# A change to a kernel

A Trainium2 kernel in raw Bass for eight cores. Each change is traced through the code before it is run; then its result is given, and at the end why.

## The inputs

From the reference program:

~~~python
D_MODEL = 1024
BATCH = 1
SEQ = 16384
DEPTH = 1
HEAD_DIM = 64
ATTN_GROUPS = ((128, 1), (512, 4), (2048, 16))
HEADS_PER_GROUP = 4
N_ATTN_HEADS = HEADS_PER_GROUP * len(ATTN_GROUPS)
ATTN_WIDTH = N_ATTN_HEADS * HEAD_DIM
ATTN_OUT_WIDTH = HEADS_PER_GROUP * HEAD_DIM
POOL_WINDOWS = (2, 4, 8, 16)
POOL_GROUP_WIDTH = D_MODEL // 16
POOL_WIDTH = POOL_GROUP_WIDTH * len(POOL_WINDOWS)
N_BRANCHES = 2
IN_WIDTH = 3 * ATTN_WIDTH + POOL_WIDTH + N_BRANCHES * D_MODEL
FFN_HIDDEN = -(-8 * D_MODEL // (3 * 256)) * 256
ROPE_THETA = 10000.0
EPS = 1e-6
NEG_INF = -1e30
kernel_name = "hybrid_dilated_attn_pool_gated_swiglu"
def setup_inputs(seed: int = 0) -> dict:
    key = jax.random.key(seed)
    ks = jax.random.split(key, 13)
    f32 = jnp.float32
    def w(k, shape, fan_in):
        return jax.random.normal(k, shape, f32) * (fan_in ** -0.5)
    def gain(k, n):
        return 1.0 + 0.1 * jax.random.normal(k, (DEPTH, n), f32)
    return {
        "x": jax.random.normal(ks[0], (BATCH, SEQ, D_MODEL), f32),
        "g_pre_mix": gain(ks[1], D_MODEL),
        "w_in": w(ks[2], (DEPTH, D_MODEL, IN_WIDTH), D_MODEL),
        "w_pool_mix": w(ks[3], (DEPTH, len(POOL_WINDOWS), POOL_GROUP_WIDTH, POOL_GROUP_WIDTH), POOL_GROUP_WIDTH),
        "pool_scale": gain(ks[4], POOL_WIDTH),
        "w_proj_attn": w(ks[5], (DEPTH, ATTN_OUT_WIDTH, D_MODEL), ATTN_OUT_WIDTH),
        "w_proj_pool": w(ks[6], (DEPTH, POOL_WIDTH, D_MODEL), POOL_WIDTH),
        "w_out": w(ks[7], (DEPTH, D_MODEL, D_MODEL), D_MODEL),
        "g_post_mix": gain(ks[8], D_MODEL),
        "g_pre_ffn": gain(ks[9], D_MODEL),
        "w_gate_up": w(ks[10], (DEPTH, D_MODEL, 2 * FFN_HIDDEN), D_MODEL),
        "w_down": w(ks[11], (DEPTH, FFN_HIDDEN, D_MODEL), FFN_HIDDEN),
        "g_post_ffn": gain(ks[12], D_MODEL),
    }
~~~

## The kernel

This version passes the check below. Parts that the changes do not touch are left out, as marked.

~~~python
import numpy as np
import concourse.bass as bass
import concourse.mybir as mybir
from concourse.bass_utils import run_bass_kernel_spmd
F32 = mybir.dt.float32
BF16 = mybir.dt.bfloat16
AF = mybir.ActivationFunctionType
ALU = mybir.AluOpType
NCORES = 8
S = 16384
D = 1024
T = S // NCORES
NT = T // 128
HT = 2048
FF = 2816
NJ = FF // 128
EPS = 1e-6
KB = 1024
# ... lines 19 to 32 left out
    def wait(self, *evs):
        for ev in evs:
            if ev is None:
                continue
            if isinstance(ev, (list, tuple)):
                self.wait(*ev)
                continue
            key = id(ev.sem)
            if self.seen.get(key, 0) >= ev.val:
                continue
            self.seen[key] = ev.val
            sem, val = ev.sem, ev.val
            self.meta.append(("wait", id(sem), val))
            self.ops.append(lambda e, sem=sem, val=val: e.wait_ge(sem, val))
    def op(self, fn, waits=(), signal=True):
        self.wait(*waits)
        if signal:
            self.count += 1
            sem, val = self.sem, self.count
            self.meta.append(("inc", id(sem), 1))
            self.ops.append(lambda e, fn=fn, sem=sem: fn(e).then_inc(sem, 1))
            return Ev(sem, val)
        self.ops.append(lambda e, fn=fn: fn(e))
        return None
    def last(self):
        return Ev(self.sem, self.count) if self.count else None
    def dma(self, out, in_, dsem, waits=(), **kw):
        self.wait(*waits)
        dsem.count += 16
        sem = dsem.sem
        self.meta.append(("inc", id(sem), 16))
        self.ops.append(lambda e, out=out, in_=in_, sem=sem, kw=kw: e.dma_start(out=out, in_=in_, **kw).then_inc(sem, 16))
        return Ev(sem, dsem.count)
# ... lines 66 to 76 left out
        self.sp = Eng("sync")
# ... lines 78 to 81 left out
            e.sem = self.new_sem("p_" + e.name)
# ... lines 83 to 88 left out
    def dsem(self, name):
        return DSem(self.new_sem(name))
    def sb(self, name, shape, dtype, off):
        esz = 2 if dtype == BF16 else 4
        n = 1
        for s_ in shape[1:]:
            n *= s_
        assert off % 32 == 0, (name, off)
        assert off + n * esz <= ARENA_BYTES, (name, off, n * esz)
        self.nsb += 1
        return self.nc.alloc_sbuf_tensor_at("%s_%d" % (name, self.nsb), list(shape), dtype, offset=ARENA_BASE + off)
    def barrier(self):
        evs = [e.last() for e in self.cengs]
        for e in self.engs:
            e.wait(*evs)
# ... lines 104 to 153 left out
class Ring:
    def __init__(self, items):
        self.items = list(items)
        self.free = [None] * len(self.items)
        self.i = 0
    def get(self):
        k = self.i % len(self.items)
        self.i += 1
        return k, self.items[k], self.free[k]
    def release(self, k, ev):
        self.free[k] = ev
def build_program(taps=(), stop_after=None):
    nc = bass.Bass("TRN2", target_bir_lowering=False)
    def din(name, shape, dt=F32):
        return nc.dram_tensor(name, list(shape), dt, kind="ExternalInput").ap()
    xh = din("xh", [HT, D])
    xo = din("xo", [T, D])
# ... lines 171 to 174 left out
    wg_d = din("wg", [8, 128, 2, 8, 128])
# ... lines 176 to 179 left out
    wout_d = din("wout", [128, 8, D])
    wgu_d = din("wgu", [NJ, 128, 2, 8, 128])
    wdn_d = din("wdn", [128, NJ, D])
    gpre_d = din("gpre", [128, 8])
    gffn_d = din("gffn", [128, 8])
    gpost_d = din("gpost", [128, D])
    gfin_d = din("gfin", [128, D])
# ... lines 187 to 194 left out
    out_d = nc.dram_tensor("out", [T, D], F32, kind="ExternalOutput").ap()
    x1s_d = nc.dram_tensor("x1s", [T, D], F32, kind="Internal").ap()
# ... lines 197 to 199 left out
    P = Prog(nc)
    pe, act, dve, pool, sp = P.pe, P.act, P.dve, P.pool, P.sp
    d_tap = P.dsem("d_tap")
    def tap(name, ap):
        if name not in tap_d:
            return
        P.barrier()
        nd = len(tap_d[name].shape)
        idx = tuple(slice(None) for _ in range(nd))
        evt = sp.dma(tap_d[name][idx], ap, d_tap)
        for e_ in P.engs:
            e_.wait(evt)
    def finish():
        P.barrier()
        P.run()
        pscm.__exit__(None, None, None)
        return nc
    pscm = nc.psum_tensor("ps", [128, 8, 512], F32)
    ps = pscm.__enter__()
    bank_free = [None] * 8
# ... lines 220 to 236 left out
    rsA = P.sb("rsA", [128, 48], F32, take(192))
# ... lines 238 to 242 left out
    R_HT = take(32 * KB)
    R_K = take(35328)
    R_Q = take(24 * KB)
    R_V = take(69 * 4 * 66 * 2)
    R_W = take(24 * KB)
    R_WS = take(8 * KB)
    R_ST = take(17 * KB)
    R_ZT = take(8 * KB)
    R_YP = take(8 * KB)
    R_PT = take(4 * KB)
    assert o <= ARENA_BYTES, o
    hT = P.sb("hT", [128, 8, 2048], BF16, R_HT)
# ... lines 255 to 279 left out
    def pq_add(group, out, in_, waits=()):
# ... lines 281 to 285 left out
    def pq_issue(n=1):
        for _ in range(n):
# ... lines 288 to 290 left out
            pq_ev[group] = pool.dma(out, in_, pq_sem[group], waits=list(waits))
# ... lines 292 to 309 left out
    for g in range(4):
        c, hf = g // 2, g % 2
        pq_add("wmix", wmixb[64 * hf:64 * hf + 64, c, 64 * hf:64 * hf + 64], wmix_d[g, :, :], waits=[ev_ms4])
    pe.wait(pq_need("ident"))
    ss_col = [0]
    rstd_mode = {"act": False}
    def rstd_chain(ev_ss, col):
        if rstd_mode["act"]:
            e1 = act.op(lambda e: e.activation(out=msA[:, col:col + 1], in_=ssA[:, col:col + 1], func=AF.Sqrt, scale=1.0 / D, bias=EPS), waits=[ev_ss])
            return dve.op(lambda e: e.reciprocal(out=rsA[:, col:col + 1], in_=msA[:, col:col + 1]), waits=[e1])
        e1 = pool.op(lambda e: e.tensor_scalar(out=msA[:, col:col + 1], in0=ssA[:, col:col + 1], scalar1=1.0 / D, scalar2=EPS,
                                               op0=ALU.mult, op1=ALU.add), waits=[ev_ss])
        e2 = pool.op(lambda e: e.tensor_tensor(out=rsA[:, col:col + 1], in0=msA[:, col:col + 1], in1=nhalf[:, :], op=ALU.pow), waits=[e1])
        return e2
# ... lines 324 to 330 left out
    def sq_accum(in_ap, col, waits, jl=None, st=None):
        jl = junks if jl is None else jl
        st = junk_st if st is None else st
        k = st["i"] % 2
        st["i"] += 1
        ev = act.op(lambda e: e.activation(out=jl[k][:, :], in_=in_ap, func=AF.Square, accum_out=ssA[:, col:col + 1]),
                    waits=list(waits) + [st["ev"][k]])
        st["ev"][k] = ev
        return ev
    d_x = [P.dsem("d_x%d" % i) for i in range(NXB_MAX)]
# ... lines 341 to 345 left out
    def pa_stage2(pd):
        (xin, xb, col, ev_rs, gvec, dst, dst_col, b2, n) = pd
        if n % 2 == 0 or pa_state.get("all_act"):
            ev_xs = act.op(lambda e: e.activation(out=xsb[b2][:, :], in_=xin[:, :], func=AF.Copy, scale=rsA[:, col:col + 1]),
                           waits=[ev_rs, xsb_free[b2]])
        else:
            ev_xs = dve.op(lambda e: e.tensor_scalar(out=xsb[b2][:, :], in0=xin[:, :], scalar1=rsA[:, col:col + 1], scalar2=None, op0=ALU.mult),
                           waits=[ev_rs, xsb_free[b2]])
        xst_free[xb] = ev_xs
        k_, bank, fr = tr_ring.get()
        psb = ps[:, bank, :].bitcast(BF16).rearrange("p (k t) -> p k t", k=8)
        pe.wait(ev_xs, fr, bank_free[bank])
        ev_tr = None
        for k in range(8):
            ev_tr = pe.op(lambda e, k=k: e.transpose(out=psb[:, k, :], in_=xsb[b2][:, k * 128:(k + 1) * 128], identity=ident[:, :]),
                          signal=(k == 7))
        xsb_free[b2] = ev_tr
        ev_ev = dve.op(lambda e: e.tensor_tensor(out=dst[:, :, dst_col:dst_col + 128], in0=psb,
                                                 in1=gvec[:, :].unsqueeze(2).to_broadcast([128, 8, 128]), op=ALU.mult), waits=[ev_tr])
        tr_ring.release(k_, ev_ev)
        bank_free[bank] = ev_ev
        return ev_ev
    def pa_issue_load(src_rows, idx):
        xb = idx % pa_nxb[0]
        return sp.dma(xst[xb][:, :], src_rows, d_x[xb], waits=[xst_free[xb]])
    def norm_transpose_tile(ev_ld, gvec, dst, dst_col, idx):
        xb = idx % pa_nxb[0]
        xin = xst[xb]
        col = ss_col[0] % 48
        ss_col[0] += 1
        ev_sq = sq_accum(xin[:, :], col, [ev_ld])
        ev_rs = rstd_chain(ev_sq, col)
# ... lines 378 to 385 left out
    def phase_a(src, ntiles, gvec, dst, between=None, pq_from=0, nxb=NXB, lag=1):
# ... lines 387 to 403 left out
    def proj_fm(wfn, rhsfn, n, extra_waits=()):
        k_, bank, fr = pj_ring.get()
        pe.wait(fr, bank_free[bank], *extra_waits)
        ev = None
        for k in range(8):
            ev = pe.op(lambda e, k=k: e.matmul(ps[:, bank, 0:n], lhsT=wfn(k), rhs=rhsfn(k), start=(k == 0), stop=(k == 7)),
                       signal=(k == 7))
# ... lines 411 to 418 left out
    d_cs = [P.dsem("d_cs%d" % i) for i in range(2)]
    cs_free = [None, None]
    cs_i = [0]
    def load_tables(col0, n=512):
        b = cs_i[0] % 2
        cs_i[0] += 1
        sp.dma(cs[b][0][:, 0:n], cos_d[:, col0:col0 + n], d_cs[b], waits=[cs_free[b]])
        ev = sp.dma(cs[b][1][:, 0:n], sin_d[:, col0:col0 + n], d_cs[b])
# ... lines 427 to 443 left out
    def rope_finish(pd):
        (ub, n, bankA, kA, evA, ev_qb, csb, ev_cs, dst, users) = pd
        kB, bankB, frB = pj_ring.get()
        ev_rot = pe.op(lambda e: e.matmul(ps[:, bankB, 0:n], lhsT=rotm[:, :], rhs=qb_t[ub][:, 0:n], start=True, stop=True),
                       waits=[ev_qb, frB, bank_free[bankB]])
        rope_state["qb_free"][ub] = ev_rot
        ev_t1 = dve.op(lambda e: e.tensor_tensor(out=t1_t[ub][:, 0:n], in0=ps[:, bankA, 0:n], in1=cs[csb][0][:, 0:n], op=ALU.mult),
                       waits=[evA, ev_cs, rope_state["t1_free"][ub]])
        ev_t2 = dve.op(lambda e: e.tensor_tensor(out=t2_t[ub][:, 0:n], in0=ps[:, bankB, 0:n], in1=cs[csb][1][:, 0:n], op=ALU.mult),
                       waits=[ev_rot, rope_state["t2_free"][ub]])
        pj_ring.release(kA, ev_t1)
        bank_free[bankA] = ev_t1
        pj_ring.release(kB, ev_t2)
        bank_free[bankB] = ev_t2
        if isinstance(dst, tuple):
# ... lines 459 to 461 left out
            ev_o = pool.op(lambda e: e.tensor_tensor(out=dst_ap, in0=i0, in1=i1, op=ALU.add), waits=[ev_t1, ev_t2])
        else:
            ev_o = pool.op(lambda e: e.tensor_tensor(out=dst, in0=t1_t[ub][:, 0:n], in1=t2_t[ub][:, 0:n], op=ALU.add), waits=[ev_t1, ev_t2])
# ... lines 465 to 468 left out
    def rope_unit(wfn, rhsfn, n, csb, ev_cs, dst, users, extra_waits=()):
        u = rope_state["u"]
        rope_state["u"] += 1
        ub = u % 2
        kA, bankA, evA = proj_fm(wfn, rhsfn, n, extra_waits)
        if rope_state.get("qb_dve"):
            ev_qb = dve.op(lambda e: e.tensor_copy(out=qb_t[ub][:, 0:n], in_=ps[:, bankA, 0:n]), waits=[evA, rope_state["qb_free"][ub]])
        else:
            ev_qb = act.op(lambda e: e.activation(out=qb_t[ub][:, 0:n], in_=ps[:, bankA, 0:n], func=AF.Copy),
                           waits=[evA, rope_state["qb_free"][ub]])
# ... lines 479 to 491 left out
    pe.wait(dve.last())
    vflip = [0]
    def v_block(wv_tile, g, tok_ap_fn, blk, extra_waits=(), evac=None):
        k_, bank, fr = pj_ring.get()
        pe.wait(fr, bank_free[bank], *extra_waits)
        ev = None
        for k in range(8):
            ev = pe.op(lambda e, k=k: e.matmul(ps[:, bank, 0:256], lhsT=tok_ap_fn(k), rhs=wv_tile[:, g, k, :], start=(k == 0), stop=(k == 7)),
                       signal=(k == 7))
        src = ps[:, bank, 0:256].rearrange("p (h d) -> p h d", h=4)
        vflip[0] += 1
        if evac == "act" or (evac is None and vflip[0] % 2):
            ev2 = act.op(lambda e: e.activation(out=vA[:, blk, :, 0:64], in_=src, func=AF.Copy), waits=[ev])
# ... lines 505 to 507 left out
        bank_free[bank] = ev2
# ... lines 509 to 544 left out
        items.append(it_rope(lambda k, pr=pr: wqk[:, 6 + pr, k, :], lambda k: hTh[:, k, 1920:2048], 128, kT[0][:, pr, 0:128], lambda: [pq_need("wk0")]))
    items.append(it_endblk())
    items.append(lambda: v_block(wvr, 0, lambda k: hTh[:, k, 1920:2048], blk_idx(0, 0, 0), extra_waits=[pq_need("wv")], evac="dve"))
    for rho in range(4):
        items.append(lambda rho=rho: v_block(wvr, 1, lambda k, rho=rho: hTh[:, k, 1536 + rho:2048:4], blk_idx(1, rho, 0), extra_waits=[pq_need("wv")], evac="dve"))
    for r in range(16):
        items.append(lambda r=r: v_block(wvr, 2, lambda k, r=r: hTh[:, k, r:2048:16], blk_idx(2, r, 0), extra_waits=[pq_need("wv")], evac="dve"))
# ... lines 552 to 567 left out
    phase_a(xo, NT, gpre, hT, between=between)
# ... lines 569 to 573 left out
    P.barrier()
# ... lines 575 to 586 left out
    P.barrier()
    ev_ones = dve.op(lambda e: e.memset(vA[:, 0:48, :, 64:66], 1.0))
    X = P.sb("X", [128, 2, 2064], F32, R_W)
    ev_uhc = []
    for c in range(2):
        ev_uhc.append(dve.op(lambda e, c=c: e.tensor_copy(out=X[:, c, 0:16], in_=uh[:, c, :])))
# ... lines 593 to 599 left out
    Y = P.sb("Y", [128, 2064], F32, R_ST)
    Z = P.sb("Z", [128, 2064], F32, R_ST + 8256)
    zT = P.sb("zT", [128, 2, 2048], BF16, R_ZT)
    ypool = P.sb("ypool", [128, 2, 2048], BF16, R_YP)
    L = 2064
    pev = [ev_X] + ev_uhc
    engs2 = [dve, pool]
    for c in range(2):
        eng = engs2[c]
        e1 = eng.op(lambda e, c=c: e.tensor_tensor(out=Y[:, 1:L], in0=X[:, c, 1:L], in1=X[:, c, 0:L - 1], op=ALU.add), waits=pev)
        if c == 0:
            e2 = eng.op(lambda e: e.tensor_tensor(out=Z[64:128, 3:L], in0=Y[64:128, 3:L], in1=Y[64:128, 1:L - 2], op=ALU.add), waits=[e1])
            fin = [(0, 64, Y), (64, 128, Z)]
            elast = e2
        else:
            e2 = eng.op(lambda e: e.tensor_tensor(out=Z[:, 3:L], in0=Y[:, 3:L], in1=Y[:, 1:L - 2], op=ALU.add), waits=[e1])
            e3 = eng.op(lambda e: e.tensor_tensor(out=Y[:, 7:L], in0=Z[:, 7:L], in1=Z[:, 3:L - 4], op=ALU.add), waits=[e2])
            e4 = eng.op(lambda e: e.tensor_tensor(out=Z[64:128, 15:L], in0=Y[64:128, 15:L], in1=Y[64:128, 7:L - 8], op=ALU.add), waits=[e3])
# ... lines 618 to 620 left out
        for (p0, p1, Sx) in fin:
# ... lines 622 to 638 left out
    for c in range(2):
        for b in range(4):
            k_, bank, fr = pj_ring.get()
            ev = pe.op(lambda e, c=c, b=b, bank=bank: e.matmul(ps[:, bank, 0:512], lhsT=wmixb[:, c, :], rhs=zT[:, c, b * 512:(b + 1) * 512], start=True, stop=True),
                       waits=[fr, bank_free[bank], pq_need("wmix")] + ev_z)
            ev2 = act.op(lambda e, c=c, b=b, bank=bank: e.activation(out=ypool[:, c, b * 512:(b + 1) * 512], in_=ps[:, bank, 0:512], func=AF.Copy,
                                                                      scale=pscale[:, c:c + 1]), waits=[ev])
            pj_ring.release(k_, ev2)
            bank_free[bank] = ev2
    P.barrier()
# ... lines 649 to 683 left out
    dve.wait(pq_need("masks"))
    def att_finish(pd):
        (g, s_, h, ub, ev_mc, ev_mp) = pd
        ko, bankO, frO = o_ring.get()
        pe.wait(frO, bank_free[bankO], ev_mc, ev_mp)
        ev = None
        for slot in range(4):
# ... lines 691 to 701 left out
        if g == 0:
            ev2 = act.op(lambda e: e.activation(out=dst, in_=src, func=AF.Copy), waits=[ev])
            acc_g0_ev[0] = ev2
        else:
            ev2 = dve.op(lambda e: e.tensor_tensor(out=dst, in0=src, in1=dst, op=ALU.add), waits=[ev, acc_g0_ev[0]])
        o_ring.release(ko, ev2)
        bank_free[bankO] = ev2
        return ev2
    att_u = 0
    for g in range(3):
        for s_ in range(4):
            for h in range(4):
                ub = att_u % 3
                att_u += 1
                pr, hf = h // 2, h % 2
                p0 = 64 * hf
                ks, (bC, bP), frS = s_ring.get()
                pe.wait(frS, bank_free[bC], bank_free[bP])
                evs = None
                for slot in range(4):
                    qs = qcols(g, s_, slot)
                    kc, _ = kcols(g, s_, slot, False)
                    kp, _ = kcols(g, s_, slot, True)
                    pe.op(lambda e, slot=slot, qs=qs, kc=kc, g=g, p0=p0, pr=pr, bC=bC: e.matmul(ps[:, bC, slot * 128:(slot + 1) * 128], lhsT=kT[g][p0:p0 + 64, pr, kc],
                                                                      rhs=qT[p0:p0 + 64, 2 * g + pr, qs], start=True, stop=True), signal=False)
                    evs = pe.op(lambda e, slot=slot, qs=qs, kp=kp, g=g, p0=p0, pr=pr, bP=bP: e.matmul(ps[:, bP, slot * 128:(slot + 1) * 128], lhsT=kT[g][p0:p0 + 64, pr, kp],
                                                                            rhs=qT[p0:p0 + 64, 2 * g + pr, qs], start=True, stop=True), signal=(slot == 3))
                ev_ec = act.op(lambda e, ub=ub, bC=bC: e.activation(out=PTc[ub][:, :], in_=ps[:, bC, :], func=AF.Exp, scale=0.125),
                               waits=[evs, pt_free[ub]])
                ev_ep = act.op(lambda e, ub=ub, bP=bP: e.activation(out=PTp[ub][:, :], in_=ps[:, bP, :], func=AF.Exp, scale=0.125))
                s_ring.release(ks, ev_ep)
                bank_free[bC] = ev_ep
                bank_free[bP] = ev_ep
                mp = MH if g == 2 else (MHP if (g == 1 or s_ == 0) else MP)
                ev_mc = dve.op(lambda e, ub=ub: e.tensor_tensor(out=PTc[ub][:, :], in0=PTc[ub][:, :], in1=masks[:, MC, :], op=ALU.mult), waits=[ev_ec])
                ev_mp = dve.op(lambda e, ub=ub, mp=mp: e.tensor_tensor(out=PTp[ub][:, :], in0=PTp[ub][:, :], in1=masks[:, mp, :], op=ALU.mult), waits=[ev_ep])
                att_q.append((g, s_, h, ub, ev_mc, ev_mp))
# ... lines 739 to 742 left out
    P.barrier()
    tap("hT", hT[:, :, :])
    tap("qT", qT[:, :, :])
    tap("kT0", kT[0][:, :, :])
    tap("kT1", kT[1][:, :, :])
    tap("kT2", kT[2][:, :, :])
    tap("vA", vA[:, :, :, :])
    tap("acc", acc[0:65, :, :])
    tap("ypool", ypool[:, :, :])
    if stop_after == "attn":
        return finish()
    wpa = P.sb("wpa", [128, 2, D], BF16, R_V)
    selb = P.sb("selb", [64, 2, 128], BF16, R_PT + 256)
    oT2 = P.sb("oT2", [128, 2, 2048], BF16, R_Q + 16 * KB)
    wpp = P.sb("wpp", [128, 2, D], BF16, R_V + 8 * KB)
    wgs = [P.sb("wgs%d" % i, [128, 2, 8, 128], BF16, R_V + 12 * KB + i * 4 * KB) for i in range(2)]
    d_wm2 = P.dsem("d_wm2")
    pool.dma(wpa[:, :, :], wpa_d[:, :, :], d_wm2)
    pool.dma(selb[:, :, :], sel_d[:, :, :], d_wm2)
    ev_wp = pool.dma(wpp[:, :, :], wpp_d[:, :, :], d_wm2)
    d_wg = [P.dsem("d_wg%d" % i) for i in range(2)]
    ev_wg_next = pool.dma(wgs[0][:, :, :, :], wg_d[0], d_wg[0])
    oT = P.sb("oT", [128, 4, 2048], BF16, R_Q)
    lnrow1 = P.sb("lnrow", [128, 2048], F32, R_ST)
    rrow = [P.sb("rrow0", [128, 2048], F32, R_ST + 8 * KB)] + \
           [P.sb("rrow%d" % (i + 1), [128, 2048], F32, R_K + i * 8 * KB) for i in range(3)]
    hirow = [P.sb("hirow%d" % i, [128, 2048], BF16, R_K + 24 * KB + i * 4 * KB) for i in range(2)]
    lorow = [P.sb("lorow0", [128, 2048], BF16, R_V + 4 * KB), P.sb("lorow1", [128, 2048], BF16, R_V + 28 * KB)]
# ... lines 771 to 777 left out
    def norm_rows(h):
        hb = h % 2
        ev_ln = act.op(lambda e: e.activation(out=lnrow1[64:65, :], in_=acc[64:65, h, :], func=AF.Ln), waits=[ex_prev[0]])
        ev_ex = act.op(lambda e: e.activation(out=rrow[h][64:65, :], in_=lnrow1[64:65, :], func=AF.Exp, scale=-1.0), waits=[ev_ln])
# ... lines 782 to 786 left out
    def norm_apply(h):
# ... lines 788 to 790 left out
        for b in range(4):
            k_, bank, fr = pj_ring.get()
            pe.op(lambda e, b=b, bank=bank: e.matmul(ps[0:64, bank, 0:512], lhsT=onesb[64:65, 0:64], rhs=hirow[hb][64:65, b * 512:(b + 1) * 512],
                                                     start=True, stop=False), waits=[fr, bank_free[bank], ev_hi, ev_lo, ev_ob], signal=False)
            ev = pe.op(lambda e, b=b, bank=bank: e.matmul(ps[0:64, bank, 0:512], lhsT=onesb[64:65, 0:64], rhs=lorow[hb][64:65, b * 512:(b + 1) * 512],
                                                          start=False, stop=True))
            ev2 = dve.op(lambda e, b=b, bank=bank: e.tensor_tensor(out=oT[0:64, h, b * 512:(b + 1) * 512], in0=ps[0:64, bank, 0:512],
                                                                   in1=acc[0:64, h, b * 512:(b + 1) * 512], op=ALU.mult), waits=[ev])
            pj_ring.release(k_, ev2)
            bank_free[bank] = ev2
            evu = ev
            oT_ev[(h, b)] = ev2
        row_free[hb] = evu
    def norm_pack(p_):
        if True:
            for b in range(4):
                k_, bank, fr = pj_ring.get()
                pe.op(lambda e, b=b, bank=bank: e.matmul(ps[:, bank, 0:512], lhsT=selb[0:64, 0, :], rhs=oT[0:64, 2 * p_, b * 512:(b + 1) * 512],
                                                         start=True, stop=False),
                      waits=[fr, bank_free[bank], ev_wp, oT_ev[(2 * p_, b)], oT_ev[(2 * p_ + 1, b)]], signal=False)
                ev = pe.op(lambda e, b=b, bank=bank: e.matmul(ps[:, bank, 0:512], lhsT=selb[0:64, 1, :], rhs=oT[0:64, 2 * p_ + 1, b * 512:(b + 1) * 512],
                                                              start=False, stop=True))
                ev2 = dve.op(lambda e, b=b, bank=bank: e.tensor_copy(out=oT2[:, p_, b * 512:(b + 1) * 512], in_=ps[:, bank, 0:512]), waits=[ev])
                pj_ring.release(k_, ev2)
                bank_free[bank] = ev2
    norm_rows(0)
    norm_rows(1)
    norm_apply(0)
    norm_rows(2)
    norm_apply(1)
    norm_rows(3)
    norm_pack(0)
    norm_apply(2)
    norm_apply(3)
    norm_pack(1)
    P.barrier()
# ... lines 827 to 968 stand in the diff
        ev_ev = dve.op(lambda e: e.tensor_tensor(out=hT[:, :, i * 128:(i + 1) * 128], in0=psb, in1=gffn[:, :].unsqueeze(2).to_broadcast([128, 8, 128]), op=ALU.mult),
# ... lines 970 to 1075 stand in the diff
    P.run()
    pscm.__exit__(None, None, None)
    return nc
def _rope_tables():
    half = 32
    inv_freq = 10000.0 ** (-(np.arange(half, dtype=np.float64) * 2.0 / 64.0))
    pos = np.arange(-HT, S, dtype=np.float64)
    ang = pos[:, None] * inv_freq[None, :]
    cos = np.cos(ang).astype(np.float32)
    sin = np.sin(ang).astype(np.float32)
    d = np.arange(128) % 64
    i = d % 32
    sgn = np.where(d < 32, -1.0, 1.0).astype(np.float32)
    C = np.ascontiguousarray(cos[:, i].T)
    Sn = np.ascontiguousarray((sin[:, i] * sgn[None, :]).T)
    return C, Sn
_PROG_CACHE = {}
def _host_inputs(x, g_pre_mix, w_in, w_pool_mix, pool_scale, w_proj_attn, w_proj_pool, w_out,
                 g_post_mix, g_pre_ffn, w_gate_up, w_down, g_post_ffn):
    f = np.float32
    x = np.asarray(x, f).reshape(S, D)
    w_in = np.asarray(w_in, f)[0]
    def chunks(wcols, n):
        nc_ = wcols.shape[1] // n
        return np.ascontiguousarray(wcols.reshape(8, 128, nc_, n).transpose(2, 1, 0, 3))
    wq = chunks(w_in[:, 0:768], 128)
    wk = chunks(w_in[:, 768:1536], 128)
    wv = chunks(w_in[:, 1536:2304], 256)
    wu = chunks(w_in[:, 2304:2560], 128)
    wga = chunks(w_in[:, 2560:3584], 128)
    wgp = chunks(w_in[:, 3584:4608], 128)
    wg = np.ascontiguousarray(np.stack([wga, wgp], axis=2))
    wmix = np.ascontiguousarray(np.asarray(w_pool_mix, f)[0])
    wpa = np.ascontiguousarray(np.asarray(w_proj_attn, f)[0].reshape(2, 128, D).transpose(1, 0, 2))
    sel = np.zeros((64, 2, 128), f)
    sel[np.arange(64), 0, np.arange(64)] = 1.0
    sel[np.arange(64), 1, np.arange(64) + 64] = 1.0
    wpp = np.ascontiguousarray(np.asarray(w_proj_pool, f)[0].reshape(2, 128, D).transpose(1, 0, 2))
    wout = np.ascontiguousarray(np.asarray(w_out, f)[0].reshape(8, 128, D).transpose(1, 0, 2))
    wgu_full = np.asarray(w_gate_up, f)[0]
    wa = chunks(wgu_full[:, 0:FF], 128)
    wb = chunks(wgu_full[:, FF:2 * FF], 128)
    wgu = np.ascontiguousarray(np.stack([wa, wb], axis=2))
    wdn = np.ascontiguousarray(np.asarray(w_down, f)[0].reshape(NJ, 128, D).transpose(1, 0, 2))
# ... lines 1120 to 1123 left out
    gpost = np.ascontiguousarray(np.broadcast_to(np.asarray(g_post_mix, f)[0][None, :], (128, D)))
    gfin = np.ascontiguousarray(np.broadcast_to(np.asarray(g_post_ffn, f)[0][None, :], (128, D)))
# ... lines 1126 to 1139 left out
    common = dict(wq=wq, wk=wk, wv=wv, wu=wu, wg=wg, wmix=wmix, wpa=wpa, sel=sel, wpp=wpp, wout=wout, wgu=wgu, wdn=wdn,
                  gpre=gpre, gffn=gffn, gpost=gpost, gfin=gfin, pscale=pscale, invw=invw, ident=ident, rotm=rotm)
    in_maps = []
    for c in range(NCORES):
# ... lines 1144 to 1149 left out
        xo = x[c * T:(c + 1) * T]
        xh_ = x[c * T - HT:c * T] if c > 0 else np.zeros((HT, D), f)
# ... lines 1152 to 1155 left out
        m.update(xh=np.ascontiguousarray(xh_), xo=np.ascontiguousarray(xo), masks=masks, invc=invc,
                 cost=np.ascontiguousarray(C[:, c * T:c * T + HT + T]), sint=np.ascontiguousarray(Sn[:, c * T:c * T + HT + T]))
        in_maps.append(m)
    return in_maps
def kernel(x, g_pre_mix, w_in, w_pool_mix, pool_scale, w_proj_attn, w_proj_pool, w_out,
# ... lines 1161 to 1166 left out
    return out.reshape(1, S, D)
~~~

## The check

Each version is built for the chip and then run in the instruction-level simulator with its race detector on. The run must end, and the outputs must be finite and agree with the reference within bounds. A version can fail by a data race, a semaphore race, a deadlock, NaN or inf, wrong values, a read of memory that it has not written, or a refusal by the build. The simulator fills memory that was never written with NaN and refuses most reads of bytes that still belong to an earlier tile.

## Change 1, to the kernel above

~~~diff
--- before.py
+++ after.py
@@ -827,142 +827,143 @@
     tap("oT", oT[0:64, :, :])
     if stop_after == "norm":
         return finish()
-    mT = P.sb("mT", [128, 8, 2048], BF16, R_K)
+    mT = [P.sb("mT%d" % i, [128, 8, 1024], BF16, R_K + i * 16 * KB) for i in range(2)]
+    wgs.append(P.sb("wgs2", [128, 2, 8, 128], BF16, R_V + 4 * KB))
+    d_wg.append(P.dsem("d_wg2"))
     sga = [P.sb("sga%d" % i, [128, 512], F32, R_V + 20 * KB + i * 2 * KB) for i in range(2)]
     sgp = [P.sb("sgp%d" % i, [128, 512], F32, R_V + 24 * KB + i * 2 * KB) for i in range(2)]
-    m1 = [P.sb("m1_%d" % i, [128, 512], F32, R_ST + i * 2 * KB) for i in range(2)]
-    m2 = [P.sb("m2_%d" % i, [128, 512], F32, R_ST + 4 * KB + i * 2 * KB) for i in range(2)]
+    m1 = [P.sb("m1_%d" % i, [128, 512], F32, R_V + 28 * KB + i * 2 * KB) for i in range(2)]
+    m2 = [P.sb("m2_%d" % i, [128, 512], F32, R_Q + 8 * KB + i * 2 * KB) for i in range(2)]
     wout = P.sb("wout", [128, 8, D], BF16, R_W)
     gpost = P.sb("gpost", [128, D], F32, R_W + 16 * KB)
-    wg_free = [None, None]
-    d_wo = P.dsem("d_wo")
-    mring = Ring([(0, 1, 2, 3), (4, 5, 6, 7)])
-    sg_free = [None, None]
-    m_free = [None, None]
-    mu = 0
-    for c in range(8):
-        wb = c % 2
-        ev_wg = ev_wg_next
-        if c + 1 < 8:
-            ev_wg_next = pool.dma(wgs[(c + 1) % 2][:, :, :, :], wg_d[c + 1], d_wg[(c + 1) % 2], waits=[wg_free[(c + 1) % 2]])
-        if c == 1:
-            for k in range(8):
-                ev_wo = pool.dma(wout[:, k, :], wout_d[:, k, :], d_wo)
-            ev_gp = sp.dma(gpost[:, :], gpost_d[:, :], P.dsem("d_gpost"))
-        for b in range(4):
-            ub = mu % 2
-            mu += 1
-            km, (b1, b2, b3, b4), frm = mring.get()
-            tok = slice(b * 512, (b + 1) * 512)
-            pe.wait(frm, bank_free[b1], bank_free[b2], bank_free[b3], bank_free[b4], ev_wg, ev_wp)
-            for k in range(8):
-                e1 = pe.op(lambda e, k=k, wb=wb, b1=b1, tok=tok: e.matmul(ps[:, b1, :], lhsT=wgs[wb][:, 0, k, :], rhs=hT[:, k, tok], start=(k == 0), stop=(k == 7)),
-                           signal=(k == 7))
-            for k in range(8):
-                e2 = pe.op(lambda e, k=k, wb=wb, b2=b2, tok=tok: e.matmul(ps[:, b2, :], lhsT=wgs[wb][:, 1, k, :], rhs=hT[:, k, tok], start=(k == 0), stop=(k == 7)),
-                           signal=(k == 7))
-            for p_ in range(2):
-                e3 = pe.op(lambda e, p_=p_, c=c, b3=b3, tok=tok: e.matmul(ps[:, b3, :], lhsT=wpa[:, p_, c * 128:(c + 1) * 128], rhs=oT2[:, p_, tok],
-                                                                          start=(p_ == 0), stop=(p_ == 1)), signal=(p_ == 1))
-            for j in range(2):
-                e4 = pe.op(lambda e, j=j, c=c, b4=b4, tok=tok: e.matmul(ps[:, b4, :], lhsT=wpp[:, j, c * 128:(c + 1) * 128], rhs=ypool[:, j, tok],
-                                                                        start=(j == 0), stop=(j == 1)), signal=(j == 1))
-            if b == 3:
-                wg_free[wb] = e2
-            ea = act.op(lambda e, ub=ub, b1=b1: e.activation(out=sga[ub][:, :], in_=ps[:, b1, :], func=AF.Sigmoid), waits=[e1, sg_free[ub]])
-            eb = act.op(lambda e, ub=ub, b2=b2: e.activation(out=sgp[ub][:, :], in_=ps[:, b2, :], func=AF.Sigmoid), waits=[e2])
-            em1 = dve.op(lambda e, ub=ub, b3=b3: e.tensor_tensor(out=m1[ub][:, :], in0=ps[:, b3, :], in1=sga[ub][:, :], op=ALU.mult), waits=[ea, e3, m_free[ub]])
-            em2 = dve.op(lambda e, ub=ub, b4=b4: e.tensor_tensor(out=m2[ub][:, :], in0=ps[:, b4, :], in1=sgp[ub][:, :], op=ALU.mult), waits=[eb, e4])
-            sg_free[ub] = em2
-            mring.release(km, em2)
-            for bb in (b1, b2, b3, b4):
-                bank_free[bb] = em2
-            eo = pool.op(lambda e, ub=ub, c=c, tok=tok: e.tensor_tensor(out=mT[:, c, tok], in0=m1[ub][:, :], in1=m2[ub][:, :], op=ALU.add), waits=[em1, em2])
-            m_free[ub] = eo
-    P.barrier()
-    tap("mT", mT[:, :, :])
-    if stop_after == "merge":
-        return finish()
-    wdn = P.sb("wdn", [128, NJ, D], BF16, R_Q + 10 * KB)
-    assert R_Q + 54 * KB <= R_W and R_K + 44 * KB <= R_Q + 10 * KB
     gfin = P.sb("gfin", [128, D], F32, R_W + 20 * KB)
     xin = [P.sb("xin%d" % i, [128, D], F32, R_ST + i * 4 * KB) for i in range(4)]
     x1b = [P.sb("x1b0", [128, D], F32, R_PT), P.sb("x1b1", [128, D], F32, R_WS), P.sb("x1b2", [128, D], F32, R_WS + 4 * KB)]
-    tb = [P.sb("tb%d" % i, [128, D], F32, R_ZT + i * 4 * KB) for i in range(2)] + [P.sb("tb2", [128, D], F32, R_Q + 54 * KB)]
-    assert R_Q + 58 * KB <= R_W
-    xs2 = [P.sb("xs2_%d" % i, [128, D], BF16, R_YP + i * 2 * KB) for i in range(2)]
-    junks2 = [P.sb("junk2_%d" % i, [128, D], BF16, R_YP + 4 * KB + i * 2 * KB) for i in range(2)]
+    tb = [P.sb("tb%d" % i, [128, D], F32, R_ZT + i * 4 * KB) for i in range(2)]
+    xs2 = [P.sb("xs2_%d" % i, [128, D], BF16, R_Q + i * 2 * KB) for i in range(2)]
+    junks2 = [P.sb("junk2_%d" % i, [128, D], BF16, R_Q + 4 * KB + i * 2 * KB) for i in range(2)]
     junk_st2 = {"i": 0, "ev": [None, None]}
+    ffT = [P.sb("ffT%d" % j, [128, 1024], BF16, R_Q + 16 * KB + j * 2 * KB) for j in range(NJ - 1)]
+    ffT.append(P.sb("ffT%d" % (NJ - 1), [128, 1024], BF16, R_YP + 4 * KB))
+    assert R_Q + 16 * KB + (NJ - 1) * 2 * KB <= R_W
+    sa = [P.sb("sa%d" % i, [128, 512], F32, R_YP + i * 2 * KB) for i in range(2)]
+    NGU = 4
+    wgu = [P.sb("wgu%d" % i, [128, 2, 8, 128], BF16, R_K + i * 4 * KB) for i in range(NGU)]
+    wdn_off = [R_K + 16 * KB + j * 2 * KB for j in range(8)] + [R_W + j * 2 * KB for j in range(8)] + \
+              [R_W + 16 * KB + j * 2 * KB for j in range(2)] + [R_ST + 8 * KB + j * 2 * KB for j in range(4)]
+    wdn = [P.sb("wdn%d" % j, [128, D], BF16, wdn_off[j]) for j in range(NJ)]
+    d_wo = P.dsem("d_wo")
     d_xi = [P.dsem("d_xi%d" % i) for i in range(4)]
     d_x1o = [P.dsem("d_x1o%d" % i) for i in range(3)]
-    xin_free = [None, None, None, None]
-    x1b_free = [None, None, None]
-    tb_free = [None, None, None]
-    xs2_free = [None, None]
-    pair_ring = Ring([(2, 3), (4, 5), (6, 7)])
-    tr_ring2 = Ring([0, 1])
+    d_gu = [P.dsem("d_gu%d" % i) for i in range(NGU)]
+    d_wd = P.dsem("d_wd")
+    xin_free = [None] * 4
+    x1b_free = [None] * 3
+    tb_free = [None] * 2
+    xs2_free = [None] * 2
+    sg_free = [None, None]
+    m_free = [None, None]
+    gu_free = [None] * NGU
+    sa_free = [None, None]
+    x1_store_ev = {}
+    tr_ring2 = Ring([6, 7])
+    chunks_m = [(hf, c) for hf in range(2) for c in range(8)]
+    wg_free = [None, None, None]
+    wg_ev = {0: ev_wg_next}
+    def issue_wg(idx):
+        if idx < len(chunks_m):
+            k = idx % 3
+            wg_ev[idx] = pool.dma(wgs[k][:, :, :, :], wg_d[chunks_m[idx][1]], d_wg[k], waits=[wg_free[k]])
+    issue_wg(1)
+    mstate = {"u": 0}
+    ev_mT = [None, None]
+    def merge_unit(idx, b):
+        hf, c = chunks_m[idx]
+        wb = wgs[idx % 3]
+        ub = mstate["u"] % 2
+        mstate["u"] += 1
+        tok = slice(hf * 1024 + b * 512, hf * 1024 + (b + 1) * 512)
+        pe.wait(bank_free[0], wg_ev[idx], ev_wp)
+        for k in range(8):
+            e1 = pe.op(lambda e, k=k: e.matmul(ps[:, 0, :], lhsT=wb[:, 0, k, :], rhs=hT[:, k, tok], start=(k == 0), stop=(k == 7)), signal=(k == 7))
+        pe.wait(bank_free[1])
+        for k in range(8):
+            e2 = pe.op(lambda e, k=k: e.matmul(ps[:, 1, :], lhsT=wb[:, 1, k, :], rhs=hT[:, k, tok], start=(k == 0), stop=(k == 7)), signal=(k == 7))
+        pe.wait(bank_free[2])
+        for j in range(2):
+            e3 = pe.op(lambda e, j=j: e.matmul(ps[:, 2, :], lhsT=wpa[:, j, c * 128:(c + 1) * 128], rhs=oT2[:, j, tok], start=(j == 0), stop=(j == 1)), signal=(j == 1))
+        pe.wait(bank_free[3])
+        for j in range(2):
+            e4 = pe.op(lambda e, j=j: e.matmul(ps[:, 3, :], lhsT=wpp[:, j, c * 128:(c + 1) * 128], rhs=ypool[:, j, tok], start=(j == 0), stop=(j == 1)), signal=(j == 1))
+        if b == 1:
+            wg_free[idx % 3] = e2
+        ea = act.op(lambda e: e.activation(out=sga[ub][:, :], in_=ps[:, 0, :], func=AF.Sigmoid), waits=[e1, sg_free[ub]])
+        eb = act.op(lambda e: e.activation(out=sgp[ub][:, :], in_=ps[:, 1, :], func=AF.Sigmoid), waits=[e2])
+        em1 = dve.op(lambda e: e.tensor_tensor(out=m1[ub][:, :], in0=ps[:, 2, :], in1=sga[ub][:, :], op=ALU.mult), waits=[ea, e3, m_free[ub]])
+        em2 = dve.op(lambda e: e.tensor_tensor(out=m2[ub][:, :], in0=ps[:, 3, :], in1=sgp[ub][:, :], op=ALU.mult), waits=[eb, e4])
+        bank_free[0] = ea
+        bank_free[1] = eb
+        bank_free[2] = em1
+        bank_free[3] = em2
+        sg_free[ub] = em2
+        eo = pool.op(lambda e: e.tensor_tensor(out=mT[hf][:, c, b * 512:(b + 1) * 512], in0=m1[ub][:, :], in1=m2[ub][:, :], op=ALU.add), waits=[em1, em2])
+        m_free[ub] = eo
+        ev_mT[hf] = eo
     def pair_ap(pr_):
         return ps[:, pr_[0]:pr_[0] + 2, :].rearrange("p a b -> p (a b)")
-    x1_store_ev = {}
-    def wout_stage1(i):
-        b = i % 4
-        ev_x = sp.dma(xin[b][:, :], xo[i * 128:(i + 1) * 128, :], d_xi[b], waits=[xin_free[b]])
-        kp, pr_, frp = pair_ring.get()
-        pe.wait(frp, bank_free[pr_[0]], bank_free[pr_[1]], ev_wo)
-        ev = None
-        for hf in range(2):
-            for k in range(8):
-                ev = pe.op(lambda e, k=k, hf=hf, pr_=pr_: e.matmul(ps[:, pr_[0] + hf, :], lhsT=mT[:, k, i * 128:(i + 1) * 128], rhs=wout[:, k, hf * 512:(hf + 1) * 512],
-                                                                  start=(k == 0), stop=(k == 7)), signal=(k == 7 and hf == 1))
-        return (i, b, kp, pr_, ev, ev_x)
     def norm_part(pr_, ev_mm, col, gvec, ev_g, b):
         yap = pair_ap(pr_)
         ev_sq = sq_accum(yap, col, [ev_mm], junks2, junk_st2)
         ev_rs = rstd_chain(ev_sq, col)
-        ev_t = dve.op(lambda e: e.scalar_tensor_tensor(out=tb[b][:, :], in0=yap, scalar=rsA[:, col:col + 1], in1=gvec[:, :], op0=ALU.mult, op1=ALU.mult),
+        return dve.op(lambda e: e.scalar_tensor_tensor(out=tb[b][:, :], in0=yap, scalar=rsA[:, col:col + 1], in1=gvec[:, :], op0=ALU.mult, op1=ALU.mult),
                       waits=[ev_rs, tb_free[b], ev_g])
-        return ev_t
     def add_part(ev_t, xres, ev_xres, outbuf, out_free, b):
         ev_o = pool.op(lambda e: e.tensor_tensor(out=outbuf[:, :], in0=tb[b][:, :], in1=xres[:, :], op=ALU.add), waits=[ev_t, ev_xres, out_free])
         tb_free[b] = ev_o
         return ev_o
-    def norm_res(pr_, ev_mm, col, gvec, ev_g, xres, ev_xres, outbuf, out_free, b):
-        ev_t = norm_part(pr_, ev_mm, col, gvec, ev_g, b)
-        ev_o = add_part(ev_t, xres, ev_xres, outbuf, out_free, b)
-        return ev_t, ev_o
-    def wout_stage2a(st):
-        (i, b, kp, pr_, ev_mm, ev_x) = st
+    xin_ev = {}
+    wst = {}
+    ev_wo_mm = {}
+    wpair = {i: (4, 5) if i < 8 or i % 2 == 0 else (2, 3) for i in range(NT)}
+    def xin_load(i):
+        b = i % 4
+        xin_ev[i] = sp.dma(xin[b][:, :], xo[i * 128:(i + 1) * 128, :], d_xi[b], waits=[xin_free[b]])
+    def next_col():
         col = ss_col[0] % 48
         ss_col[0] += 1
-        ev_t = norm_part(pr_, ev_mm, col, gpost, ev_gp, i % 3)
-        pair_ring.release(kp, ev_t)
-        bank_free[pr_[0]] = ev_t
-        bank_free[pr_[1]] = ev_t
-        return (i, b, ev_t, ev_x)
-    def wout_stage2add(st):
-        (i, b, ev_t, ev_x) = st
+        return col
+    def wout_mm(i):
+        if i + 2 < NT:
+            xin_load(i + 2)
+        hf, t0 = i // 8, (i % 8) * 128
+        p0, p1 = wpair[i]
+        pe.wait(bank_free[p0], bank_free[p1], ev_wo, ev_mT[hf])
+        for h2 in range(2):
+            for k in range(8):
+                ev = pe.op(lambda e, k=k, h2=h2: e.matmul(ps[:, p0 + h2, :], lhsT=mT[hf][:, k, t0:t0 + 128], rhs=wout[:, k, h2 * 512:(h2 + 1) * 512],
+                                                          start=(k == 0), stop=(k == 7)), signal=(k == 7 and h2 == 1))
+        ev_wo_mm[i] = ev
+    def wout_res(i):
         xb = i % 3
-        ev_o = add_part(ev_t, xin[b], ev_x, x1b[xb], x1b_free[xb], i % 3)
-        xin_free[b] = ev_o
-        ev_st = sp.dma(x1s_d[i * 128:(i + 1) * 128, :], x1b[xb][:, :], d_x1o[xb], waits=[ev_o])
-        x1_store_ev[i] = ev_st
-        return (i, xb, ev_o, ev_st)
-    def wout_stage2b1(st):
-        (i, b, ev_o, ev_st) = st
-        col2 = ss_col[0] % 48
-        ss_col[0] += 1
-        ev_sq = sq_accum(x1b[b][:, :], col2, [ev_o], junks2, junk_st2)
-        ev_rs = rstd_chain(ev_sq, col2)
-        return (i, b, ev_st, col2, ev_rs)
-    def wout_stage2b2(st):
-        (i, b, ev_st, col2, ev_rs) = st
-        b2 = i % 2
-        ev_xs = act.op(lambda e: e.activation(out=xs2[b2][:, :], in_=x1b[b][:, :], func=AF.Copy, scale=rsA[:, col2:col2 + 1]), waits=[ev_rs, xs2_free[b2]])
-        x1b_free[b] = [ev_xs, ev_st]
+        ev_t = norm_part(wpair[i], ev_wo_mm[i], next_col(), gpost, ev_gp, i % 2)
+        for bk in wpair[i]:
+            bank_free[bk] = ev_t
+        ev_o = add_part(ev_t, xin[i % 4], xin_ev[i], x1b[xb], x1b_free[xb], i % 2)
+        xin_free[i % 4] = ev_o
+        x1_store_ev[i] = sp.dma(x1s_d[i * 128:(i + 1) * 128, :], x1b[xb][:, :], d_x1o[xb], waits=[ev_o])
+        wst[i] = (ev_t, ev_o)
+    def wout_sq(i):
+        col = next_col()
+        ev_sq = sq_accum(x1b[i % 3][:, :], col, [wst[i][1]], junks2, junk_st2)
+        wst[i] = wst[i] + (col, rstd_chain(ev_sq, col))
+    def wout_tr(i):
+        ev_t, ev_o, col, ev_rs = wst[i]
+        b2, xb = i % 2, i % 3
+        ev_xs = act.op(lambda e: e.activation(out=xs2[b2][:, :], in_=x1b[xb][:, :], func=AF.Copy, scale=rsA[:, col:col + 1]), waits=[ev_rs, xs2_free[b2]])
+        x1b_free[xb] = [ev_xs, x1_store_ev[i]]
         k_, bank, fr = tr_ring2.get()
         psb = ps[:, bank, :].bitcast(BF16).rearrange("p (k t) -> p k t", k=8)
         pe.wait(ev_xs, fr, bank_free[bank])
-        ev_tr = None
         for k in range(8):
             ev_tr = pe.op(lambda e, k=k: e.transpose(out=psb[:, k, :], in_=xs2[b2][:, k * 128:(k + 1) * 128], identity=ident[:, :]), signal=(k == 7))
         xs2_free[b2] = ev_tr
@@ -970,106 +971,110 @@
                        waits=[ev_tr])
         tr_ring2.release(k_, ev_ev)
         bank_free[bank] = ev_ev
-    wgu_boot = [P.sb("wgub%d" % i, [128, 2, 8, 128], BF16, R_Q + i * 4 * KB) for i in range(2)]
-    d_gub = [P.dsem("d_gub%d" % i) for i in range(2)]
-    boot_ev = [pool.dma(wgu_boot[i][:, :, :, :], wgu_d[i], d_gub[i]) for i in range(2)]
-    d_wd = P.dsem("d_wd")
-    ev_gf = sp.dma(gfin[:, :], gfin_d[:, :], P.dsem("d_gfin"))
-    st1, st2, st3, st4 = {}, {}, {}, {}
-    for it in range(NT + 4):
-        if it < NT:
-            st1[it] = wout_stage1(it)
-        if 0 <= it - 3 < NT:
-            st3[it - 3] = wout_stage2add(st2[it - 3])
-        if 0 <= it - 4 < NT:
-            st4[it - 4] = wout_stage2b1(st3[it - 4])
-        if 0 <= it - 1 < NT:
-            st2[it - 1] = wout_stage2a(st1[it - 1])
-        if 0 <= it - 4 < NT:
-            wout_stage2b2(st4[it - 4])
-    P.barrier()
-    tap("h2T", hT[:, :, :])
-    if stop_after == "wout":
-        return finish()
-    ffT = P.sb("ffT", [128, NJ, 1024], BF16, R_K)
-    wgu = [P.sb("wgu%d" % i, [128, 2, 8, 128], BF16, R_W + i * 4 * KB) for i in range(3)]
-    sa = [P.sb("sa%d" % i, [128, 512], F32, R_W + 12 * KB + i * 2 * KB) for i in range(2)]
-    d_gu = [P.dsem("d_gu%d" % i) for i in range(3)]
-    gu_free = [None, None, None]
-    sa_free = [None, None]
-    d_x1i = [P.dsem("d_x1i%d" % i) for i in range(2)]
-    d_out = [P.dsem("d_out%d" % i) for i in range(2)]
-    obuf = x1b
-    obuf_free = [x1b_free[0], x1b_free[1]]
-    tb_free = [pool.last(), pool.last(), pool.last()]
-    ab_ring = Ring([(0, 1), (2, 3)])
-    pair_ring2 = Ring([(4, 5), (6, 7)])
-    out_evs = []
-    fu = 0
-    gl = 0
+        wst[i] = ev_ev
+    def wout_steps(tiles, slot):
+        for lag, step in ((1, wout_res), (0, wout_mm), (2, wout_sq), (3, wout_tr)):
+            if slot - lag in tiles:
+                step(tiles[slot - lag])
     loads = [(hf, j) for hf in range(2) for j in range(NJ)]
     ld_ev = {}
     def issue_gu(idx):
+        if idx < len(loads):
+            k = idx % NGU
+            ld_ev[idx] = pool.dma(wgu[k][:, :, :, :], wgu_d[loads[idx][1]], d_gu[k], waits=[gu_free[k]])
+    for n in range(16):
+        if n % 2 == 0:
+            issue_wg(n // 2 + 2)
+        if n == 2:
+            for k in range(8):
+                ev_wo = pool.dma(wout[:, k, :], wout_d[:, k, :], d_wo)
+            ev_gp = sp.dma(gpost[:, :], gpost_d[:, :], P.dsem("d_gpost"))
+            ev_gf = sp.dma(gfin[:, :], gfin_d[:, :], P.dsem("d_gfin"))
+        merge_unit(n // 2, n % 2)
+    xin_load(0)
+    xin_load(1)
+    slots0 = {0: 0, 1: 1, 3: 2, 4: 3, 6: 4, 7: 5, 9: 6, 10: 7}
+    for n in range(16):
+        if n % 2 == 0:
+            issue_wg(8 + n // 2 + 2)
+        merge_unit(8 + n // 2, n % 2)
+        wout_steps(slots0, n - 1)
+        if n == 12:
+            for k in range(NGU):
+                gu_free[k] = ev_wo_mm[7]
+        if n >= 12 and n - 12 < NGU - 1:
+            issue_gu(n - 12)
+    dve.wait(ev_mT[1])
+    fu = 0
+    ff_ev = {}
+    def up_unit(idx, b):
+        nonlocal fu
         hf, j = loads[idx]
-        b = idx % 3
-        ld_ev[idx] = pool.dma(wgu[b][:, :, :, :], wgu_d[j], d_gu[b], waits=[gu_free[b]])
-    ld_ev[0], ld_ev[1] = boot_ev
-    def wgu_buf(idx):
-        return wgu_boot[idx] if idx < 2 else wgu[idx % 3]
-    for hf in range(2):
-        for j in range(NJ):
-            idx = hf * NJ + j
-            if idx + 2 < len(loads):
-                issue_gu(idx + 2)
-            if hf == 0:
-                ev_wd = pool.dma(wdn[:, j, :], wdn_d[:, j, :], d_wd)
-            wb = idx % 3
-            wbuf = wgu_buf(idx)
+        wbuf = wgu[idx % NGU]
+        ub = fu % 2
+        fu += 1
+        tok = slice(hf * 1024 + b * 512, hf * 1024 + (b + 1) * 512)
+        ba, bb = 0, 1
+        pe.wait(bank_free[ba], ld_ev[idx], [wst[hf * 8 + 4 * b + t] for t in range(4)])
+        for k in range(8):
+            e1 = pe.op(lambda e, k=k: e.matmul(ps[:, ba, :], lhsT=wbuf[:, 0, k, :], rhs=hT[:, k, tok], start=(k == 0), stop=(k == 7)), signal=(k == 7))
+        pe.wait(bank_free[bb])
+        for k in range(8):
+            e2 = pe.op(lambda e, k=k: e.matmul(ps[:, bb, :], lhsT=wbuf[:, 1, k, :], rhs=hT[:, k, tok], start=(k == 0), stop=(k == 7)), signal=(k == 7))
+        if b == 1:
+            gu_free[idx % NGU] = e2
+        es = act.op(lambda e: e.activation(out=sa[ub][:, :], in_=ps[:, ba, :], func=AF.Silu), waits=[e1, sa_free[ub]])
+        ef = dve.op(lambda e: e.tensor_tensor(out=ffT[j][:, b * 512:(b + 1) * 512], in0=ps[:, bb, :], in1=sa[ub][:, :], op=ALU.mult), waits=[es, e2])
+        sa_free[ub] = ef
+        bank_free[ba] = es
+        bank_free[bb] = ef
+        ff_ev[(hf, j, b)] = ef
+    d_x1i = [P.dsem("d_x1i%d" % i) for i in range(2)]
+    d_out = [P.dsem("d_out%d" % i) for i in range(2)]
+    pair_ring2 = Ring([(4, 5), (6, 7)])
+    out_evs = []
+    obuf_free = [None, None]
+    def down_tile(hf, il):
+        i = hf * 8 + il
+        b = i % 2
+        ev_x1 = sp.dma(xin[b][:, :], x1s_d[i * 128:(i + 1) * 128, :], d_x1i[b], waits=[xin_free[b], x1_store_ev[i]])
+        kp, pr_, frp = pair_ring2.get()
+        pe.wait(frp, bank_free[pr_[0]], bank_free[pr_[1]], ev_wd)
+        for h2 in range(2):
+            for j in range(NJ):
+                ev = pe.op(lambda e, j=j, h2=h2: e.matmul(ps[:, pr_[0] + h2, :], lhsT=ffT[j][:, il * 128:(il + 1) * 128],
+                                                          rhs=wdn[j][:, h2 * 512:(h2 + 1) * 512], start=(j == 0), stop=(j == NJ - 1)),
+                           signal=(j == NJ - 1 and h2 == 1), waits=[ff_ev[(hf, j, il // 4)]])
+        ev_t = norm_part(pr_, ev, next_col(), gfin, ev_gf, b)
+        pair_ring2.release(kp, ev_t)
+        bank_free[pr_[0]] = ev_t
+        bank_free[pr_[1]] = ev_t
+        ev_o = add_part(ev_t, xin[b], ev_x1, x1b[b], obuf_free[b], b)
+        xin_free[b] = ev_o
+        obuf_free[b] = sp.dma(out_d[i * 128:(i + 1) * 128, :], x1b[b][:, :], d_out[b], waits=[ev_o])
+        out_evs.append(obuf_free[b])
+    slots1 = {1 + i: 8 + i for i in range(8)}
+    for u in range(2 * NJ):
+        if u % 2 == 0:
+            issue_gu(u // 2 + NGU - 1)
+        up_unit(u // 2, u % 2)
+        wout_steps(slots1, u)
+        j = u - 14
+        if 0 <= j < NJ:
+            ev_wd = pool.dma(wdn[j][:, :], wdn_d[:, j, :], d_wd, waits=[ev_wo_mm[15], ev_gw, xin_free[2], xin_free[3]])
+        if u == 12:
+            ev_gw = dve.last()
             for b in range(2):
-                ub = fu % 2
-                fu += 1
-                tok = slice(hf * 1024 + b * 512, hf * 1024 + (b + 1) * 512)
-                ka, (ba, bb), fra = ab_ring.get()
-                pe.wait(fra, bank_free[ba], bank_free[bb], ld_ev[idx])
-                for k in range(8):
-                    e1 = pe.op(lambda e, k=k, wbuf=wbuf, ba=ba, tok=tok: e.matmul(ps[:, ba, :], lhsT=wbuf[:, 0, k, :], rhs=hT[:, k, tok], start=(k == 0), stop=(k == 7)),
-                               signal=(k == 7))
-                for k in range(8):
-                    e2 = pe.op(lambda e, k=k, wbuf=wbuf, bb=bb, tok=tok: e.matmul(ps[:, bb, :], lhsT=wbuf[:, 1, k, :], rhs=hT[:, k, tok], start=(k == 0), stop=(k == 7)),
-                               signal=(k == 7))
-                if b == 1:
-                    gu_free[wb] = e2
-                es = act.op(lambda e, ub=ub, ba=ba: e.activation(out=sa[ub][:, :], in_=ps[:, ba, :], func=AF.Silu), waits=[e1, sa_free[ub]])
-                ef = dve.op(lambda e, ub=ub, bb=bb, j=j, b=b: e.tensor_tensor(out=ffT[:, j, b * 512:(b + 1) * 512], in0=ps[:, bb, :], in1=sa[ub][:, :], op=ALU.mult),
-                            waits=[es, e2])
-                sa_free[ub] = ef
-                ab_ring.release(ka, ef)
-                bank_free[ba] = ef
-                bank_free[bb] = ef
-        ev_ff = dve.last()
-        for il in range(8):
-            i = hf * 8 + il
-            b = i % 2
-            ev_x1 = sp.dma(xin[b][:, :], x1s_d[i * 128:(i + 1) * 128, :], d_x1i[b], waits=[xin_free[b], x1_store_ev[i]])
-            kp, pr_, frp = pair_ring2.get()
-            pe.wait(frp, bank_free[pr_[0]], bank_free[pr_[1]], ev_wd, ev_ff)
-            ev = None
-            for h2 in range(2):
-                for j in range(NJ):
-                    ev = pe.op(lambda e, j=j, h2=h2, pr_=pr_, il=il: e.matmul(ps[:, pr_[0] + h2, :], lhsT=ffT[:, j, il * 128:(il + 1) * 128],
-                                                                               rhs=wdn[:, j, h2 * 512:(h2 + 1) * 512], start=(j == 0), stop=(j == NJ - 1)),
-                               signal=(j == NJ - 1 and h2 == 1))
-            col = ss_col[0] % 48
-            ss_col[0] += 1
-            ev_t, ev_o = norm_res(pr_, ev, col, gfin, ev_gf, xin[b], ev_x1, obuf[b], obuf_free[b], b)
-            pair_ring2.release(kp, ev_t)
-            bank_free[pr_[0]] = ev_t
-            bank_free[pr_[1]] = ev_t
-            xin_free[b] = ev_o
-            ev_out = sp.dma(out_d[i * 128:(i + 1) * 128, :], obuf[b][:, :], d_out[b], waits=[ev_o])
-            obuf_free[b] = ev_out
-            out_evs.append(ev_out)
-        dve.wait(pe.last())
+                obuf_free[b] = x1b_free[b]
+    for il in range(8):
+        down_tile(0, il)
+    dve.wait(pe.last())
+    for u in range(2 * NJ):
+        if u % 2 == 0:
+            issue_gu(NJ + u // 2 + NGU - 1)
+        up_unit(NJ + u // 2, u % 2)
+    for il in range(8):
+        down_tile(1, il)
     sp.wait(out_evs[-1], out_evs[-2])
     for e_ in P.cengs:
         e_.wait(out_evs[-1], out_evs[-2])
~~~

### Trace

1. Diff order.
 - mT becomes two [128,8,1024] halves at R_K and R_K+16K. wgs2 and its semaphore are new at R_V+4K. m1 moves to R_V+28K, m2 to R_Q+8K.
 - gfin, xin, x1b and tb are declared earlier, and tb drops to two. xs2 and junks2 move to R_Q. ffT becomes 22 tiles (R_Q+16K upward, the last at R_YP+4K). sa is at R_YP, four wgu at R_K, and 22 wdn pieces in four regions.
 - Merge units use banks 0-3, each freed separately. wout pairs are (4,5) and (2,3), transposes use 6 and 7.
 - wout of the first half runs inside the second-half merge, and wout of the second half inside the first FFN pass.
 - Two barriers go, and `dve.wait(ev_mT[1])` is new. down_tile waits on `ff_ev` and `ev_wd`.

2. Space. R_Q is 24 KB and R_V is 36432 bytes, so R_W is at least 61008 above R_Q. ffT0..20 end at 16K+42K = 59392, which fits. wgu fills R_K 0-16K and wdn0..7 fill 16-32K of 35328 bytes. R_W holds wdn8..15 (0-16K), wdn16,17 (16-20K) and gfin (20-24K). wdn18..21 take R_ST 8-16K of 17K. R_YP holds sa (0-4K) and ffT21 (4-6K).

3. Merge-time neighbours. R_V holds wpa 0-4, wgs2 4-8, wpp 8-12, wgs0/1 12-20, sga 20-24, sgp 24-28, m1 28-32. R_Q holds xs2 0-4, junks2 4-8, m2 8-12, oT2 16-24. These are disjoint. wgs2 covers lorow0, m1 covers lorow1 and xs2 covers oT; the kept `P.barrier()` before them orders those old uses.

4. wgs ring. `issue_wg(1)` comes first. At n=0 load 2 goes to slot 2. At n=2 load 3 goes to slot 0, waiting on e2 of chunk 0 (set at n=1). At n=14 load 9 goes to slot 0 after chunk 6. The second loop starts at load 10, slot 1, freed by chunk 7, and the last is load 15 at n=10. No index is skipped, and PE waited on the previous fill of each slot before e2.

5. Merge buffers. Does eb lack a wait for sgp? The ea ahead of it on ACT waits on em2 of two units back, which covers both. em2 lacks `m_free`, but em1 ahead of it on DVE waits on it. Bank 0 is freed by ea, 1 by eb, 2 by em1, 3 by em2: each is its bank's only reader.

6. Slots in the second merge loop (slot = n-1). Slot 0 is mm0. Slot 1 is res0, mm1. Slot 2 is res1, sq0. Slot 3 is mm2, sq1, tr0. Slot 10 is res6, mm7, tr5. Slot 11 is res7, sq6; slot 12 is sq7, tr6; slot 13 is tr7. n reaches 15, slot 14, so all run. Every mm follows the res that set `bank_free[4]` and `[5]`. mm0 waits on `ev_mT[0]`, by then the final half-0 add.

7. Does tr0 overwrite hT that merging still needs? tr0..7 write columns 0-1023, while half-1 merge units read 1024-2047. Half-0 reads precede the transpose on PE. Matmuls complete in program order according to the Trainium skill's TensorE page, and the DVE write waits on `ev_tr`. The rows are strided, so the bounding ranges interleave, but the bytes are disjoint. tr8..15 come after every merge matmul on PE, and half-0 up units read only columns 0-1023.

8. x1b, three deep. res3 is in slot 5, tr0 in slot 3; res4 slot 7, tr1 slot 4; res7 slot 11, tr4 slot 9. In slots1, res(i) is in slot i-6 and tr(i-3) in slot i-7. `x1b_free` therefore holds both the ACT copy and the store before each reuse. xin_load(i+2) reuses the slot of res(i-2), already emitted. tb and xs2 have their own free events.

9. wgu over mT[0]. At n=12 `gu_free[k] = ev_wo_mm[7]`, set at slot 10 (n=11), the last reader of mT[0]. Loads 0,1,2 go at n=12,13,14 and load 3 at u=0. Then load idx+3 uses slot (idx-1)%4, freed by e2 of idx-1. The first loop ends with load 24 and the next starts with 25. Each semaphore has one load in flight.

10. wdn. Pieces go at u=14..35. mT[1] and wout are last read by mm15 (u=8), gpost by res15 (u=9), before `ev_gw` at u=12. xin[2] and xin[3] are last read by res14 and res15, held by `xin_free[2]` and `[3]`. All 22 loads share d_wd, and PE waits only for the full 352, so the hazard of partial counts from several DMAs does not arise.

11. ffT over merge data. ffT0..20 cover oT2, wpa, wgs, wpp, sga, sgp and m1. `dve.wait(ev_mT[1])` covers pool's m1 reads and the DVE reads behind them, and each ef waits on an up-projection matmul behind all merge matmuls. sa over ypool: the ACT write waits on e1, again after the ypool matmuls on PE. ffT21 likewise.

12. Up and down. Unit (0,0) waits on wst[0..3] and (0,1) on wst[4..7], all transpose events by then. Half 1 needs wst[8..15], finished in slot 11. slots1 alternates (4,5) for even tiles and (2,3) for odd, and banks 2 and 3 carry the last merge's em1 and em2. Down tiles take (4,5) and (6,7) with `bank_free`.
 - ff_ev index il//4 matches tokens il*128. Before half 1 rewrites ffT, `dve.wait(pe.last())` follows all half-0 down matmuls.
 - obuf 0 was last tile 15 (tr15 in slot 11) and obuf 1 tile 13 (slot 9), so the u==12 copy of `x1b_free` is final. `xin_free[0]` and `[1]` come from res12 and res13; each x1s read waits on its store.

13. Removed barriers. Early gpost and gfin loads land in R_W after the kept barrier. Statistic columns: assuming 32 in phase A, wout takes 32-47 and 0-15, down 16-31, so no column repeats within these phases.

14. Deadlock and closures. Each wait names an event emitted earlier in one sequential emission, so no cycle can form. Deferred lambdas use helper locals or bound defaults. `ev_wo`, `ev_gp`, `ev_wd` and `ev_gw` are assigned before the helpers or loads evaluate them. wst is a tuple until tr replaces it, and no up unit reads it sooner.

15. Weighing. No fault was found. The riskiest new access is DVE writing hT columns of tiles 0-7 during the half-1 merge, closed by `waits=[ev_tr]` and the disjoint columns. Next is wdn over four dead regions, closed by its wait list. What remains is the left-out layout and how the detector treats interleaved strides. The forecast is a pass.

Verdict before the run: it passes the check (chance of passing: 87 in 100).

### Result

The version passed the check. It also gave the right result on a Trainium2 chip.

## Why change 1 passed

A near version failed with a data race:

~~~text
PsumBankConflict: PSUM bank conflict (core 0): Activation READ(ps) and the earlier PE WRITE(ps) both use PSUM bank 4, partitions 0-31, and nothing orders them: the earlier instruction is PE instruction #2651 and engine Activation is only synchronized with PE instructions through #2644.
Prior Instruction I-3326 :  PE Matmult out=[dt.float32@ps_set+2048:[[4096, 128], [1, 512]]] in=[dt.bfloat16@wout_91_133_set+2048:[[8192, 128], [1, 512]], dt.bfloat16@mT0_80_122_set+2176:[[8192, 128], [1, 128]]] start_tensor_calc=False stop_tensor_calc=False tile_size=(128, 128) tile_position=(0, 0) 
[cut]
~~~

From that version to this one (the hunks that bear on the fault; 4 others are left out):

~~~diff
--- before.py
+++ after.py
@@ -937,15 +937,16 @@
             xin_load(i + 2)
         hf, t0 = i // 8, (i % 8) * 128
-        pe.wait(bank_free[WPAIR[0]], bank_free[WPAIR[1]], ev_wo, ev_mT[hf])
+        p0, p1 = wpair[i]
+        pe.wait(bank_free[p0], bank_free[p1], ev_wo, ev_mT[hf])
         for h2 in range(2):
             for k in range(8):
-                ev = pe.op(lambda e, k=k, h2=h2: e.matmul(ps[:, WPAIR[0] + h2, :], lhsT=mT[hf][:, k, t0:t0 + 128], rhs=wout[:, k, h2 * 512:(h2 + 1) * 512],
+                ev = pe.op(lambda e, k=k, h2=h2: e.matmul(ps[:, p0 + h2, :], lhsT=mT[hf][:, k, t0:t0 + 128], rhs=wout[:, k, h2 * 512:(h2 + 1) * 512],
                                                           start=(k == 0), stop=(k == 7)), signal=(k == 7 and h2 == 1))
         ev_wo_mm[i] = ev
     def wout_res(i):
         xb = i % 3
-        ev_t = norm_part(WPAIR, ev_wo_mm[i], next_col(), gpost, ev_gp, i % 2)
-        bank_free[WPAIR[0]] = ev_t
-        bank_free[WPAIR[1]] = ev_t
+        ev_t = norm_part(wpair[i], ev_wo_mm[i], next_col(), gpost, ev_gp, i % 2)
+        for bk in wpair[i]:
+            bank_free[bk] = ev_t
         ev_o = add_part(ev_t, xin[i % 4], xin_ev[i], x1b[xb], x1b_free[xb], i % 2)
         xin_free[i % 4] = ev_o
@@ -973,5 +974,5 @@
         wst[i] = ev_ev
     def wout_steps(tiles, slot):
-        for lag, step in ((0, wout_mm), (1, wout_res), (2, wout_sq), (3, wout_tr)):
+        for lag, step in ((1, wout_res), (0, wout_mm), (2, wout_sq), (3, wout_tr)):
             if slot - lag in tiles:
                 step(tiles[slot - lag])
~~~

The tightest place is PSUM pair (4, 5), used by consecutive tiles in the first half. `slots0` puts tiles 0 and 1 in slots 0 and 1, so slot 1 holds both `wout_res(0)` and `wout_mm(1)`. `wout_mm` waits on whatever `bank_free[p0]` and `bank_free[p1]` hold when it is emitted, and only `wout_res` refreshes them, with `ev_t`. The order `((1, wout_res), (0, wout_mm), ...)` makes tile 1's wait name tile 0's `ev_t`. That DVE event depends on the statistics chain and so also covers ACT's `Square` read.

The near version had `((0, wout_mm), (1, wout_res), ...)`, so tile 1's matmuls waited on a stale event and could overwrite tile 0's result. The message fits: the PE write is at `ps_set+2048`, which is 4*512, bank 4. Its operand `mT0...+2176` is 2*1024+128, that is k=2, t0=128, tile 1. The ACT read is likely tile 0's `Square`; the message does not print it. The rule comes from the message and from the Trainium skill's PSUM page: two engines on one bank and quadrant must be ordered.

In the second half `wpair` alternates pairs, so from tile 10 on each tile waits on the residual step two tiles back, emitted earlier. Tile 8 waits on tile 7's residual step, and tile 9 on the last merge unit's `em1` and `em2`, all emitted earlier too.

The trace in hindsight. The forecast was right. Step 6 decided it: it ran the slots and found "Every mm follows the res that set `bank_free[4]` and `[5]`", exactly what the near version broke in slot 1. Step 12 added the alternating pairs. Step 13 rested on an assumed 32 columns from phase A, whose code is partly left out. Step 15 ranked the `hT` column writes as riskiest, while the near run shows the pair reuse was the tighter place. The pass settles its doubts for the checker: neither the left-out layout nor the interleaved strides of `hT` drew a report. The separate chip run gave the right result.

To carry over. When software-pipelined steps share a PSUM bank and waits are read from a Python variable at emission, check that the previous tile's reader step is emitted, and updates that variable, before the next tile's writer in every slot that holds both.
